# A change to a kernel

A Trainium2 kernel in Tile for eight cores. Each change is traced through the code before it is run; then its result is given, and at the end why.

## The inputs

From the reference program:

~~~python
D_MODEL = 1024
BATCH = 1
SEQ = 1024
DEPTH = 1
DEC_BATCH = 1
DEC_SEQ = 256
PAST_LEN = 128
GRID_W = 64
N_HEADS = 8
HEAD_DIM = 64
ATTN_WIDTH = N_HEADS * HEAD_DIM
CONV_WIDTH = D_MODEL - ATTN_WIDTH
WIN_H_MAX = 8
WIN_W = 16
Q_COL_BLOCK = 16
K_COL_BLOCK = Q_COL_BLOCK + WIN_W
D_FF = 2816
PROJ_WIDTH = 3 * ATTN_WIDTH + 3 * CONV_WIDTH + 2 * D_MODEL
DEEPNORM_ALPHA = (2 * DEPTH) ** 0.25
DEEPNORM_BETA = (8 * DEPTH) ** -0.25
LN_EPS = 1e-5
kernel_name = 'hybrid_natten_shortconv_deepnorm_encoder'
_first_inputs = setup_float32
_narrow_inputs = setup_float32
~~~

## The kernel

This version passes the check below. Lines that stand in the diff are not repeated here, as marked.

~~~python
import numpy as np
import concourse.bass as bass
from concourse import mybir
from concourse.masks import make_identity
BF = mybir.dt.bfloat16
F32 = mybir.dt.float32
OP = mybir.AluOpType
ACT = mybir.ActivationFunctionType
ALPHA = 2.0 ** 0.25
EPS = 1e-5
AXES = ("core_a", "core_b", "hbm")
# ... lines 12 to 17 stand in the diff
    }
def kernel(tc, ins, outs):
    nc = tc.nc
    pid = nc.partition_id()
    D = 1024
    KD = 8
    FF = 2816
    HT = 164
    xp = ins["x_prompt"][0]
    xs = ins["x_sample"][0]
    w_in = ins["w_in"][0]
    b_in = ins["b_in"][0]
    w_up = ins["ffn_w_up"][0]
    w_dn = ins["ffn_w_down"][0]
    qj = np.arange(64)
    js = np.clip(qj - 8, 0, 48)
    valid = (qj[None, :] >= js[:, None]) & (qj[None, :] < js[:, None] + 16)
# ... lines 35 to 42 stand in the diff
    edge_c = nc.inline_tensor(edge_np, "edge_mask")
    rpb_pad = nc.dram_tensor("rpb_pad", [64, 15, 128], BF)
    from contextlib import ExitStack
    with ExitStack() as es:
# ... lines 47 to 54 stand in the diff
        def shared(when, shape, dt, name):
            size = int(np.prod(shape[1:])) * (4 if dt == F32 else 2)
            off = cursor[when]
            cursor[when] = off + (size + 127) // 128 * 128
            return PE.tile(shape, dt, name=name, offset=off)
        def mm_bank():
            return PS.tile([128, 512], F32, name="mmb")
        def tr_bank(shape, dt):
            return PT.tile(shape, dt, name="trb")
        ident = P1.tile([128, 128], BF, name="ident")
# ... lines 65 to 96 stand in the diff
        rowload(rows[0], 120, 8, ins["ln1_b"][0])
        rowload(rows[0], 0, 44, ins["ffn_b_up"][0])
        rowload(rows[0], 44, 44, cw[0])
        rowload(rows[1], 0, 44, cw[1])
# ... lines 101 to 133 stand in the diff
            nc.sync.dma_start(out=w[:], in_=w_in_k[:, :, 3072 + s * 512:3072 + (s + 1) * 512])
            wg.append(w)
        wbr = []
        wba = ins["w_br_attn"][0].rearrange("(r p) c -> p r c", p=64)
        wbc = ins["w_br_conv"][0].rearrange("(r p) c -> p r c", p=64)
        for s in range(2):
            w = wslot([128, 8, 512])
            nc.sync.dma_start(out=w[0:64], in_=wba[:, :, s * 512:(s + 1) * 512])
            nc.sync.dma_start(out=w[64:128], in_=wbc[:, :, s * 512:(s + 1) * 512])
            wbr.append(w)
        wo = []
        w_o_k = ins["w_o"][0].rearrange("(k p) c -> p k c", p=128)
        for s in range(2):
            w = wslot([128, KD, 512])
            nc.sync.dma_start(out=w[:], in_=w_o_k[:, :, s * 512:(s + 1) * 512])
            wo.append(w)
        wu = []
        w_up_k = w_up.rearrange("(k p) c -> p k c", p=128)
        for s in range(11):
            w = wslot([128, KD, 512])
            nc.sync.dma_start(out=w[:, :, 0:256], in_=w_up_k[:, :, s * 256:(s + 1) * 256])
            nc.sync.dma_start(out=w[:, :, 256:512], in_=w_up_k[:, :, FF + s * 256:FF + (s + 1) * 256])
            wu.append(w)
        wd = []
        w_dn_k = w_dn.rearrange("(k p) c -> p k c", p=128)
        for s in range(6):
            n = 4 if s < 5 else 2
# ... lines 161 to 224 stand in the diff
        for base, offs in groups:
            tb = tr_bank([128, 8, 64], BF)
            for j, o in enumerate(offs):
                nc.tensor.transpose(tb[:, j, :], vT[:, o:o + 128], ident[0:64, 0:64])
            nc.vector.tensor_copy(Vn[:, base:base + len(offs), :], tb[:, 0:len(offs), :])
        send = P1.tile([128, 8, HT], BF, name="send")
        recv = P1.tile([128, 8, HT], BF, name="recv")
        nc.gpsimd.memset(send[:, 0, 0:1], 0.0)
# ... lines 233 to 272 stand in the diff
            s1 = PR.tile([128, 512], F32, name="s1")
            nm = st[:, 4 * n:4 * n + 1]
            nc.vector.tensor_tensor_reduce(s1[:, 0:nk], sb[:, 0:nk], table.rearrange("p a b -> p (a b)"),
                                           -1.0, 3e38, OP.add, OP.min, nm)
# ... lines 277 to 294 stand in the diff
                    elif win[h] % 2 == 0:
                        vi = win[h] // 2 + c
                    else:
                        vi = 8 + (win[h] - 1) // 2 + c
# ... lines 299 to 330 stand in the diff
        mT = shared("late", [128, KD, HT], BF, "mT")
        for m in range(8):
            pa = mm_bank()
            pc = mm_bank()
            w = wbr[m // 4]
            ms = slice((m % 4) * 128, (m % 4) * 128 + 128)
            for r in range(8):
                nc.tensor.matmul(pa[:, 0:HT], lhsT=w[0:64, r, ms], rhs=recv[0:64, r, :], start=r == 0, stop=r == 7)
                nc.tensor.matmul(pc[:, 0:HT], lhsT=w[64:128, r, ms], rhs=recv[64:128, r, :], start=r == 0, stop=r == 7)
            m1 = PR.tile([128, HT], F32, name="m1")
            m2 = PR.tile([128, HT], F32, name="m2")
# ... lines 342 to 491 stand in the diff
~~~

## The check

Each version is built for the chip and then run in the instruction-level simulator with its race detector on. The run must end, and the outputs must be finite and agree with the reference within bounds. A version can fail by a data race, a semaphore race, a deadlock, NaN or inf, wrong values, a read of memory that it has not written, or a refusal by the build. The simulator fills memory that was never written with NaN and refuses most reads of bytes that still belong to an earlier tile. Tile gives a tile its slot at its first write; tiles of one tag take their slots in the order in which the code first writes them, while other ready work may be reordered; a deadlock over slots is found when the kernel is built.

## Change 1, to the kernel above

~~~diff
--- before.py
+++ after.py
@@ -12,6 +12,8 @@
 NEG = -1e30
 def input_shard_spec():
     return {
+        "x_prompt": (None, AXES, None),
+        "x_sample": (None, AXES, None),
         "attn_rpb": (None, AXES, None, None),
         "sc_conv_w": (None, None, AXES),
         "sc_conv_b": (None, AXES),
@@ -35,8 +37,9 @@
     mask_np = np.where(valid, 0.0, NEG).astype(np.float32)
     mask_c = nc.inline_tensor(np.concatenate([mask_np, mask_np], 0), "attn_mask")
     pp = np.arange(128)
-    quad_c = nc.inline_tensor(
-        np.where(pp[:, None] % 32 == pp[None, :] % 32, 0.25, 0.0).astype(np.float32), "quad_mean")
+    tok_c = nc.inline_tensor(np.concatenate(
+        [np.where(pp[:, None] % t == pp[None, :] % t, t / 128.0, 0.0) for t in (64, 32)], 1).astype(np.float32),
+        "token_mean")
     edge_np = np.ones((8, 4), np.float32)
     edge_np[0, 0] = edge_np[0, 2] = 0.0
     edge_np[7, 1] = edge_np[7, 3] = 0.0
@@ -47,8 +50,8 @@
         P1 = es.enter_context(tc.sbuf_pool(name="p1", bufs=1))
         PE = es.enter_context(tc.sbuf_pool(name="pe", bufs=1))
         PW = es.enter_context(tc.sbuf_pool(name="pw", bufs=11))
-        PX = es.enter_context(tc.sbuf_pool(name="px", bufs=4))
         PR = es.enter_context(tc.sbuf_pool(name="pr", bufs=2))
+        PH = es.enter_context(tc.sbuf_pool(name="ph", bufs=3))
         PS = es.enter_context(tc.psum_pool(name="ps", bufs=5))
         PT = es.enter_context(tc.psum_pool(name="pt", bufs=3))
         cursor = {"early": 0, "late": 0}
@@ -65,32 +68,75 @@
         make_identity(nc, ident[:])
         ones = P1.tile([128, 128], BF, name="ones")
         nc.vector.memset(ones[:], 1.0 / D)
-        eps = P1.tile([128, 1], F32, name="eps")
-        nc.vector.memset(eps[:], EPS)
-        xnat = []
-        for t in range(10):
-            xt = PX.tile([128, D], BF, name="xnat")
-            src = xp[t * 128:(t + 1) * 128, :] if t < 8 else xs[(t - 8) * 128:(t - 7) * 128, :]
-            nc.sync.dma_start(out=xt[:], in_=src)
-            xnat.append(xt)
+        q = nc.gpsimd
+        def wslot(shape):
+            return PW.tile(shape, BF, name="wslot")
+        xpn = shared("early", [128, D], BF, "xpn")
+        xsn = shared("early", [32, D], BF, "xsn")
+        nc.sync.dma_start(out=xpn[:], in_=xp)
+        nc.sync.dma_start(out=xsn[:], in_=xs)
+        rA = shared("early", [128, 10, KD, 64], BF, "rA")
+        rB = shared("early", [128, 10, KD, 64], BF, "rB")
+        rS = shared("early", [128, 10, KD, 32], BF, "rS")
+        nc.vector.memset(rA[:, 9], 0.0)
+        nc.vector.memset(rB[:, 0], 0.0)
+        nc.vector.memset(rS[:, 0:10:9], 0.0)
+        rows = [shared("early", [128, 128], BF, f"rows{i}") for i in range(4)]
+        for r in rows[::-1]:
+            nc.vector.memset(r[:], 0.0)
+        rp = shared("early", [15, 128], BF, "rp")
+        nc.vector.memset(rp[:], 0.0)
+        Tn = shared("early", [128, 8, 64], BF, "Tn")
+        Ts = shared("early", [128, 16, 64], BF, "Ts")
+        nc.vector.memset(Ts[:], 0.0)
         wq = shared("early", [128, KD, 384], BF, "wq")
         w_in_k = w_in.rearrange("(k p) c -> p k c", p=128)
         order = [0, 5, 1, 3, 2, 4]
         for n, g in enumerate(order):
             nc.scalar.dma_start(out=wq[:, :, n * 64:(n + 1) * 64],
                                 in_=w_in_k[:, :, bass.ds(pid * 64 + g * 512, 64)])
-        rows = [shared("early", [128, 128], BF, f"rows{i}") for i in range(3)]
-        for r in rows:
-            nc.gpsimd.memset(r[:], 0.0)
-        q = nc.gpsimd
+        for n, g in enumerate(order):
+            nc.scalar.dma_start(out=rows[3][n // 2:n // 2 + 1, (n % 2) * 64:(n % 2) * 64 + 64],
+                                in_=b_in[bass.ds(pid * 64 + g * 512, 64)].unsqueeze(0))
+        cw = ins["ffn_conv_w"][0]
+        nc.sync.dma_start(out=rows[3][3:6, 64:128], in_=ins["sc_conv_w"][0])
+        nc.sync.dma_start(out=rows[3][6:7, 64:128], in_=ins["sc_conv_b"][:, :])
+        sxA = P1.tile([128, KD, 64], BF, name="sxA")
+        sxB = P1.tile([128, KD, 64], BF, name="sxB")
+        sxS = P1.tile([128, KD, 32], BF, name="sxS")
+        xo = P1.tile([128, KD, HT], BF, name="xo")
+        tb = tr_bank([128, KD, 128], BF)
+        for k in range(KD):
+            nc.tensor.transpose(tb[:, k, :], xpn[:, k * 128:(k + 1) * 128], ident[:])
+        nc.scalar.copy(sxA[:], tb[:, :, 0:64])
+        nc.vector.tensor_copy(sxB[:], tb[:, :, 64:128])
+        tbs = tr_bank([128, KD, 32], BF)
+        for k in range(KD):
+            nc.tensor.transpose(tbs[:, k, :], xsn[:, k * 128:(k + 1) * 128], ident[0:32, 0:32])
+        nc.vector.tensor_copy(sxS[:], tbs[:])
+        pieces = [(rA[:, 1:9], sxA), (rB[:, 1:9], sxB), (rS[:, 1:9], sxS)]
+        with tc.collective(replica_groups=[list(range(8))], shared_outs=[p_[0] for p_ in pieces], sems=3) as cc:
+            incs = [cc.remote_dma_broadcast_einops(d, s_[:], remote_sem=sem, repeat="R p k t -> S p R k t")
+                    for (d, s_), sem in zip(pieces, cc.sems)]
+            for (d, s_), sem, inc in zip(pieces, cc.sems, incs):
+                cc.wait_inc(sem, inc, acquire=[d])
+        nc.vector.tensor_copy(xo[:, :, 1:65], sxA[:])
+        nc.vector.tensor_copy(xo[:, :, 65:129], sxB[:])
+        nc.vector.tensor_copy(xo[:, :, 131:163], sxS[:])
+        maskt = shared("early", [128, 64], F32, "maskt")
+        q.dma_start(out=rp[:, 48:79], in_=ins["attn_rpb"][0, 0])
+        q.dma_start(out=maskt[:], in_=mask_c[:, :])
+        q.dma_start(out=rpb_pad[:, :, :].rearrange("q d c -> d q c"), in_=rp[:].unsqueeze(1).to_broadcast([15, 64, 128]))
+        def skew(d0, n):
+            return bass.AP(rpb_pad, 63 + d0 * 128, [[1919, 64], [128, n], [1, 64]])
+        q.dma_start(out=Tn[0:64], in_=skew(3, 8))
+        q.dma_start(out=Tn[64:128], in_=skew(3, 8))
+        q.dma_start(out=Ts[0:64, 0:15, :], in_=skew(0, 15))
+        q.dma_start(out=Ts[64:128, 1:16, :], in_=skew(0, 15))
+        nc.gpsimd.tensor_tensor(Tn[:], Tn[:], maskt[:].unsqueeze(1).to_broadcast([128, 8, 64]), OP.add)
+        nc.gpsimd.tensor_tensor(Ts[:], Ts[:], maskt[:].unsqueeze(1).to_broadcast([128, 16, 64]), OP.add)
         def rowload(tile, r0, n, src):
-            q.dma_start(out=tile[r0:r0 + n, :], in_=src.rearrange("(n c) -> n c", c=128))
-        cw = ins["ffn_conv_w"][0]
-        for n, g in enumerate(order):
-            q.dma_start(out=rows[1][88 + n // 2:89 + n // 2, (n % 2) * 64:(n % 2) * 64 + 64],
-                        in_=b_in[bass.ds(pid * 64 + g * 512, 64)].unsqueeze(0))
-        q.dma_start(out=rows[1][91:94, 64:128], in_=ins["sc_conv_w"][0])
-        q.dma_start(out=rows[1][94:95, 64:128], in_=ins["sc_conv_b"][:, :])
+            nc.sync.dma_start(out=tile[r0:r0 + n, :], in_=src.rearrange("(n c) -> n c", c=128))
         rowload(rows[0], 88, 16, b_in[3072:5120])
         rowload(rows[0], 104, 8, ins["b_o"][0])
         rowload(rows[0], 112, 8, ins["ln1_g"][0])
@@ -101,33 +147,6 @@
         rowload(rows[1], 44, 44, cw[2])
         rowload(rows[2], 0, 44, ins["ffn_conv_b"][0])
         rowload(rows[2], 44, 8, ins["ffn_b_down"][0])
-        rp = shared("early", [15, 128], BF, "rp")
-        nc.vector.memset(rp[:], 0.0)
-        q.dma_start(out=rp[:, 48:79], in_=ins["attn_rpb"][0, 0])
-        q.dma_start(out=rpb_pad[:, :, :].rearrange("q d c -> d q c"), in_=rp[:].unsqueeze(1).to_broadcast([15, 64, 128]))
-        maskt = shared("early", [128, 64], F32, "maskt")
-        q.dma_start(out=maskt[:], in_=mask_c[:, :])
-        Tn = shared("early", [128, 8, 64], BF, "Tn")
-        Ts = shared("early", [128, 16, 64], BF, "Ts")
-        nc.vector.memset(Ts[:], 0.0)
-        def skew(d0, n):
-            return bass.AP(rpb_pad, 63 + d0 * 128, [[1919, 64], [128, n], [1, 64]])
-        q.dma_start(out=Tn[0:64], in_=skew(3, 8))
-        q.dma_start(out=Tn[64:128], in_=skew(3, 8))
-        q.dma_start(out=Ts[0:64, 0:15, :], in_=skew(0, 15))
-        q.dma_start(out=Ts[64:128, 1:16, :], in_=skew(0, 15))
-        nc.gpsimd.tensor_tensor(Tn[:], Tn[:], maskt[:].unsqueeze(1).to_broadcast([128, 8, 64]), OP.add)
-        nc.gpsimd.tensor_tensor(Ts[:], Ts[:], maskt[:].unsqueeze(1).to_broadcast([128, 16, 64]), OP.add)
-        edge = P1.tile([128, 4], F32, name="edge")
-        q.dma_start(out=edge[:], in_=edge_c[bass.ds(pid, 1), :].to_broadcast([128, 4]))
-        quad = P1.tile([128, 128], F32, name="quad")
-        q.dma_start(out=quad[:], in_=quad_c[:, :])
-        g2p = P1.tile([128, D], BF, name="g2p")
-        b2p = P1.tile([128, D], BF, name="b2p")
-        g2s = P1.tile([128, 256], BF, name="g2s")
-        b2s = P1.tile([128, 256], BF, name="b2s")
-        def wslot(shape):
-            return PW.tile(shape, BF, name="wslot")
         wg = []
         for s in range(4):
             w = wslot([128, KD, 512])
@@ -161,64 +180,57 @@
             w = wslot([128, 4, D])
             nc.sync.dma_start(out=w[:, 0:n, :], in_=w_dn_k[:, 4 * s:4 * s + n, :])
             wd.append(w)
-        nc.sync.dma_start(out=g2p[:], in_=ins["ln2_g"][:, :].to_broadcast([128, D]))
-        nc.sync.dma_start(out=b2p[:], in_=ins["ln2_b"][:, :].to_broadcast([128, D]))
-        for t, src in ((g2s, ins["ln2_g"][:, :]), (b2s, ins["ln2_b"][:, :])):
-            for j in range(4):
-                nc.sync.dma_start(out=t[32 * j:32 * j + 32, :],
-                                  in_=src[:, 256 * j:256 * j + 256].to_broadcast([32, 256]))
-        XW = 1288
-        xT = shared("early", [128, KD, XW], BF, "xT")
-        for c0, n in ((0, 2), (1026, 2), (1284, 4)):
-            nc.vector.memset(xT[:, :, c0:c0 + n], 0.0)
-        def tcol(t):
-            return 2 + 128 * t if t < 8 else 1028 + 128 * (t - 8)
-        for t in range(10):
-            tb = tr_bank([128, KD, 128], BF)
-            for k in range(KD):
-                nc.tensor.transpose(tb[:, k, :], xnat[t][:, k * 128:(k + 1) * 128], ident[:])
-            dst = xT[:, :, tcol(t):tcol(t) + 128]
-            if t % 2 == 0:
-                nc.vector.tensor_copy(dst, tb[:])
-            else:
-                nc.scalar.copy(dst, tb[:])
-        cols = P1.tile([128, 384], F32, name="cols")
-        for i in range(3):
+        cols = P1.tile([128, 512], F32, name="cols")
+        def columns(i):
             tb = tr_bank([128, 128], BF)
             nc.tensor.transpose(tb[:], rows[i][:], ident[:])
             nc.vector.tensor_copy(cols[:, i * 128:(i + 1) * 128], tb[:])
+        columns(3)
         c_bup, c_w0, c_bg, c_bo, c_g1, c_b1 = 0, 44, 88, 104, 112, 120
-        c_w1, c_w2, c_qkv, c_sc = 128, 172, 216, 219
+        c_w1, c_w2, c_qkv, c_sc = 128, 172, 384, 387
         c_cb, c_bd = 256, 300
         def col(c):
             return cols[:, c:c + 1]
-        xo = P1.tile([128, KD, HT], BF, name="xo")
-        pv = nc.vector.partition_id()
-        nc.vector.tensor_copy(xo[:, :, 0:130], xT[:, :, bass.ds(pv * 128 + 1, 130)])
-        nc.vector.tensor_copy(xo[:, :, 130:164], xT[:, :, bass.ds(pv * 32 + 1027, 34)])
         qsc = P1.tile([128, 2], F32, name="qsc")
         nc.vector.memset(qsc[0:64, 0:1], 0.125)
         nc.vector.memset(qsc[64:128, 0:1], 1.0)
         nc.vector.tensor_tensor(qsc[:, 1:2], col(c_qkv), qsc[:, 0:1], OP.mult)
         NT = 1280
         qkv = [shared("early", [128, NT], BF, f"qkv{i}") for i in range(3)]
+        z = shared("early", [128, 1284], BF, "z")
+        za = shared("early", [128, 1284], BF, "za")
+        for c0 in (0, 1025, 1026, 1283):
+            nc.gpsimd.memset(z[64:128, c0:c0 + 1], 0.0)
+        def part(ap, c):
+            if c == 2:
+                return ap[:, 1024:1280].rearrange("p (r t) -> p r t", t=32)
+            return ap[:, 0:1024].rearrange("p (r h t) -> p r h t", h=2, t=64)[:, :, c, :]
         for c in range(3):
+            src = (rA, rB, rS)[c]
             n = 512 if c < 2 else 256
-            x0 = 2 + 512 * c if c < 2 else 1028
             for i in range(3):
                 pb = mm_bank()
                 for k in range(KD):
                     nc.tensor.matmul(pb[:, 0:n], lhsT=wq[:, k, i * 128:(i + 1) * 128],
-                                     rhs=xT[:, k, x0:x0 + n], start=k == 0, stop=k == KD - 1)
-                dst = qkv[i][:, 512 * c:512 * c + n]
+                                     rhs=src[:, 1:9, k, :], start=k == 0, stop=k == KD - 1)
+                dst = part(qkv[i], c)
+                sp = pb[:, 0:n].rearrange("p (r t) -> p r t", r=8)
                 if i == 0:
-                    nc.scalar.activation(dst, pb[:, 0:n], ACT.Identity, bias=qsc[:, 1:2], scale=qsc[:, 0:1])
+                    nc.scalar.activation(dst, sp, ACT.Identity, bias=qsc[:, 1:2], scale=qsc[:, 0:1])
                 elif i == 1:
-                    nc.vector.tensor_scalar(dst, pb[:, 0:n], col(c_qkv + 1), None, OP.add)
+                    nc.vector.tensor_scalar(dst, sp, col(c_qkv + 1), None, OP.add)
                 else:
-                    nc.scalar.activation(dst, pb[:, 0:n], ACT.Identity, bias=col(c_qkv + 2))
+                    nc.scalar.activation(dst, sp, ACT.Identity, bias=col(c_qkv + 2))
+            if c == 1:
+                nc.vector.tensor_tensor(z[64:128, 1:1025], qkv[0][64:128, 0:1024], qkv[1][64:128, 0:1024], OP.mult)
+        nc.vector.tensor_tensor(z[64:128, 1027:1283], qkv[0][64:128, 1024:1280], qkv[1][64:128, 1024:1280], OP.mult)
         qT, kT, vT = (t[0:64] for t in qkv)
-        gcT, uT, gbT = (t[64:128] for t in qkv)
+        gbT = qkv[2][64:128]
+        pv = nc.vector.partition_id()
+        nc.vector.tensor_copy(xo[:, :, 0:1], rB[:, bass.ds(pv, 1), :, 63:64].rearrange("p r k t -> p (r k) t"))
+        nc.vector.tensor_copy(xo[:, :, 129:130], rA[:, bass.ds(pv + 2, 1), :, 0:1].rearrange("p r k t -> p (r k) t"))
+        nc.vector.tensor_copy(xo[:, :, 130:131], rS[:, bass.ds(pv, 1), :, 31:32].rearrange("p r k t -> p (r k) t"))
+        nc.vector.tensor_copy(xo[:, :, 163:164], rS[:, bass.ds(pv + 2, 1), :, 0:1].rearrange("p r k t -> p (r k) t"))
         Vn = shared("early", [128, 17, 64], BF, "Vn")
         groups = [(0, [128 * j for j in range(8)]), (8, [128 * j + 64 for j in range(7)]),
                   (15, [1024, 1152])]
@@ -233,40 +245,57 @@
         nc.gpsimd.memset(send[:, 7, 129:130], 0.0)
         nc.gpsimd.memset(send[:, 0, 130:131], 0.0)
         nc.gpsimd.memset(send[:, 7, 163:164], 0.0)
-        z = shared("early", [128, 1284], BF, "z")
-        za = shared("early", [128, 1284], BF, "za")
-        for c0 in (0, 1025, 1026, 1283):
-            nc.gpsimd.memset(z[64:128, c0:c0 + 1], 0.0)
-        nc.vector.tensor_tensor(z[64:128, 1:1025], gcT[:, 0:1024], uT[:, 0:1024], OP.mult)
-        nc.vector.tensor_tensor(z[64:128, 1027:1283], gcT[:, 1024:1280], uT[:, 1024:1280], OP.mult)
         cs = lambda i: cols[64:128, c_sc + i:c_sc + i + 1]
-        nc.vector.tensor_scalar(za[64:128, 1:1283], z[64:128, 1:1283], cs(1), cs(3), OP.mult, OP.add)
-        nc.vector.scalar_tensor_tensor(za[64:128, 1:1283], z[64:128, 0:1282], cs(0), za[64:128, 1:1283], OP.mult, OP.add)
-        nc.vector.scalar_tensor_tensor(za[64:128, 1:1283], z[64:128, 2:1284], cs(2), za[64:128, 1:1283], OP.mult, OP.add)
-        nc.vector.tensor_tensor(send[64:128, :, 1:129], za[64:128, 1:1025].rearrange("p (s t) -> p s t", t=128),
-                                gbT[:, 0:1024].rearrange("p (s t) -> p s t", t=128), OP.mult)
-        nc.vector.tensor_tensor(send[64:128, :, 131:163], za[64:128, 1027:1283].rearrange("p (s t) -> p s t", t=32),
-                                gbT[:, 1024:1280].rearrange("p (s t) -> p s t", t=32), OP.mult)
-        def halos(p0):
+        zb, ze = z[64:128], za[64:128, 1:1283]
+        gp_ = nc.gpsimd
+        gp_.tensor_scalar(ze, zb[:, 1:1283], cs(1), cs(3), OP.mult, OP.add)
+        zt = shared("early", [128, 1284], BF, "zt")[64:128, 1:1283]
+        for tap in (0, 2):
+            gp_.tensor_scalar(zt, zb[:, tap:tap + 1282], cs(tap), None, OP.mult)
+            gp_.tensor_tensor(ze, ze, zt, OP.add)
+        gp_.tensor_tensor(send[64:128, :, 1:129], za[64:128, 1:1025].rearrange("p (s t) -> p s t", t=128),
+                          gbT[:, 0:1024].rearrange("p (s t) -> p s t", t=128), OP.mult)
+        gp_.tensor_tensor(send[64:128, :, 131:163], za[64:128, 1027:1283].rearrange("p (s t) -> p s t", t=32),
+                          gbT[:, 1024:1280].rearrange("p (s t) -> p s t", t=32), OP.mult)
+        def halos(eng, p0):
             s = send[p0:p0 + 64]
-            nc.vector.tensor_copy(s[:, 0:7, 129:130], s[:, 1:8, 1:2])
-            nc.vector.tensor_copy(s[:, 1:8, 0:1], s[:, 0:7, 128:129])
-            nc.vector.tensor_copy(s[:, 0:7, 163:164], s[:, 1:8, 131:132])
-            nc.vector.tensor_copy(s[:, 1:8, 130:131], s[:, 0:7, 162:163])
-        halos(64)
+            eng.tensor_copy(s[:, 0:7, 129:130], s[:, 1:8, 1:2])
+            eng.tensor_copy(s[:, 1:8, 0:1], s[:, 0:7, 128:129])
+            eng.tensor_copy(s[:, 0:7, 163:164], s[:, 1:8, 131:132])
+            eng.tensor_copy(s[:, 1:8, 130:131], s[:, 0:7, 162:163])
+        halos(gp_, 64)
         st = P1.tile([128, 40], F32, name="st")
-        def attend(n, rows_i, prompt):
+        for i in (0, 1, 2):
+            columns(i)
+        gh = P1.tile([128, 16], F32, name="gh")
+        nc.vector.tensor_scalar(gh[:], cols[:, c_bg:c_bg + 16], 0.5, None, OP.mult)
+        tg = P1.tile([128, 16, HT], F32, name="tg")
+        gates = iter(range(16))
+        def gate():
+            m = next(gates, None)
+            if m is None:
+                return
+            pb = mm_bank()
+            w = wg[m // 4]
+            for k in range(KD):
+                nc.tensor.matmul(pb[:, 0:HT], lhsT=w[:, k, (m % 4) * 128:(m % 4) * 128 + 128],
+                                 rhs=xo[:, k, :], start=k == 0, stop=k == KD - 1)
+            nc.scalar.activation(tg[:, m, :], pb[:, 0:HT], ACT.Tanh, bias=gh[:, m:m + 1], scale=0.5)
+        blocks = [(r, r + 1, True) for r in range(0, 16, 2)] + [(r, r + 1, False) for r in range(0, 4, 2)]
+        state = {}
+        def scores(n):
+            i0, i1, prompt = blocks[n]
             nk = 512 if prompt else 256
-            win = [min(max(i - 4, 0), 8) if prompt else 0 for i in rows_i]
+            win = [min(max(i - 4, 0), 8) if prompt else 0 for i in (i0, i1)]
             tb0 = 0 if prompt else 1024
-            bases = [w - i + 7 for w, i in zip(win, rows_i)]
+            bases = [w - i + 7 for w, i in zip(win, (i0, i1))]
             if bases[0] == bases[1]:
                 assert bases[0] == 3
                 table = Tn[:, 0:nk // 64, :]
             else:
                 table = Ts[:, bases[0]:bases[0] + nk // 64, :]
             sb = mm_bank()
-            for h, i in enumerate(rows_i):
+            for h, i in enumerate((i0, i1)):
                 k0 = tb0 + 64 * win[h]
                 nc.tensor.matmul(sb[64 * h:64 * h + 64, 0:nk], lhsT=qT[:, tb0 + 64 * i:tb0 + 64 * i + 64],
                                  rhs=kT[:, k0:k0 + nk], start=True, stop=True)
@@ -277,18 +306,28 @@
             pr = PR.tile([128, 512], BF, name="pr")
             sm = st[:, 4 * n + 1:4 * n + 2]
             nc.scalar.activation(pr[:, 0:nk], s1[:, 0:nk], ACT.Exp, bias=nm, scale=-1.0, accum_out=sm)
+            state[n] = (win, nk, pr, sm)
+        def normed(n):
+            win, nk, pr, sm = state[n]
             rs = st[:, 4 * n + 2:4 * n + 3]
             nc.vector.reciprocal(rs, sm)
             pn = PR.tile([128, 512], BF, name="pn")
             nc.vector.tensor_scalar(pn[:, 0:nk], pr[:, 0:nk], rs, None, OP.mult)
+            state[n] = (win, nk, pn)
+        def turned(n):
+            win, nk, pn = state[n]
             tb = tr_bank([128, 4, 128], BF)
             nch = nk // 128
             for c in range(nch):
                 nc.tensor.transpose(tb[:, c, :], pn[:, c * 128:(c + 1) * 128], ident[:])
             pT = PR.tile([128, 4, 128], BF, name="pT")
             nc.vector.tensor_copy(pT[:, 0:nch, :], tb[:, 0:nch, :])
+            state[n] = (win, nch, pT)
+        def values(n):
+            win, nch, pT = state.pop(n)
+            i0, i1, prompt = blocks[n]
             yb = tr_bank([64, 128], F32)
-            for h, i in enumerate(rows_i):
+            for h in range(2):
                 for c in range(nch):
                     if not prompt:
                         vi = 15 + c
@@ -299,32 +338,41 @@
                     nc.tensor.matmul(yb[:, 64 * h:64 * h + 64], lhsT=Vn[:, vi, :],
                                      rhs=pT[:, c, 64 * h:64 * h + 64], start=c == 0, stop=c == nch - 1)
             if prompt:
-                nc.scalar.copy(send[0:64, rows_i[0] // 2, 1:129], yb[:])
+                nc.scalar.copy(send[0:64, i0 // 2, 1:129], yb[:])
             else:
-                s0 = 4 * (rows_i[0] // 2)
+                s0 = 4 * (i0 // 2)
                 nc.scalar.copy(send[0:64, s0:s0 + 4, 131:163], yb[:].rearrange("p (s t) -> p s t", t=32))
-        n = 0
-        for p in range(8):
-            attend(n, (2 * p, 2 * p + 1), True)
-            n += 1
-        for p in range(2):
-            attend(n, (2 * p, 2 * p + 1), False)
-            n += 1
-        halos(0)
+        nb = len(blocks)
+        for i in range(nb + 2):
+            if i < nb:
+                scores(i)
+            if i >= 1:
+                gate()
+            if 1 <= i <= nb:
+                normed(i - 1)
+                turned(i - 1)
+            if i < 4:
+                gate()
+            if i >= 2:
+                values(i - 2)
+        halos(nc.vector, 0)
         with tc.collective(replica_groups=[list(range(8))], shared_outs=[recv[:]], sems=1) as cc:
             (rsem,) = cc.sems
             inc = cc.remote_dma_broadcast_einops(recv[:], send[:], remote_sem=rsem, rearrange="R p S t -> S p R t")
             cc.wait_inc(rsem, inc, acquire=[recv[:]])
-        gh = P1.tile([128, 16], F32, name="gh")
-        nc.vector.tensor_scalar(gh[:], cols[:, c_bg:c_bg + 16], 0.5, None, OP.mult)
-        tg = P1.tile([128, 16, HT], F32, name="tg")
-        for m in range(16):
-            pb = mm_bank()
-            w = wg[m // 4]
-            for k in range(KD):
-                nc.tensor.matmul(pb[:, 0:HT], lhsT=w[:, k, (m % 4) * 128:(m % 4) * 128 + 128],
-                                 rhs=xo[:, k, :], start=k == 0, stop=k == KD - 1)
-            nc.scalar.activation(tg[:, m, :], pb[:, 0:HT], ACT.Tanh, bias=gh[:, m:m + 1], scale=0.5)
+        for _ in range(16):
+            gate()
+        edge = P1.tile([128, 4], F32, name="edge")
+        q.dma_start(out=edge[:], in_=edge_c[bass.ds(pid, 1), :].to_broadcast([128, 4]))
+        tok = P1.tile([128, 256], F32, name="tok")
+        q.dma_start(out=tok[:], in_=tok_c[:, :])
+        g2 = [P1.tile([128, n], BF, name=f"g2{n}") for n in (512, 256)]
+        b2 = [P1.tile([128, n], BF, name=f"b2{n}") for n in (512, 256)]
+        for ts, src in ((g2, ins["ln2_g"][:, :]), (b2, ins["ln2_b"][:, :])):
+            for t, n in zip(ts, (512, 256)):
+                tk = n // 8
+                for j in range(D // n):
+                    q.dma_start(out=t[tk * j:tk * j + tk, :], in_=src[:, n * j:n * j + n].to_broadcast([tk, n]))
         xa = P1.tile([128, KD, HT], F32, name="xa")
         for k in range(KD):
             nc.gpsimd.tensor_scalar(xa[:, k, :], xo[:, k, :], ALPHA, col(c_bo + k), OP.mult, OP.add)
@@ -342,150 +390,176 @@
             nc.vector.scalar_tensor_tensor(m1[:], tg[:, m, :], 1.0, pa[:, 0:HT], OP.add, OP.mult)
             nc.vector.scalar_tensor_tensor(m2[:], tg[:, 8 + m, :], 1.0, pc[:, 0:HT], OP.add, OP.mult)
             nc.gpsimd.tensor_tensor(mT[:, m, :], m1[:], m2[:], OP.add)
-        y = shared("late", [128, KD, HT], F32, "y")
-        yb16 = shared("late", [128, KD, HT], BF, "yb16")
+        y = shared("late", [128, KD, HT], BF, "y")
         ysq = shared("late", [128, KD, HT], BF, "ysq")
-        for m in range(8):
+        pm = tr_bank([128, 512], F32)
+        pq = tr_bank([128, 512], F32)
+        dummy = P1.tile([128, 1], F32, name="dummy")
+        nc.scalar.activation(dummy[:], gh[:, 0:1], ACT.Gelu_apprx_tanh)
+        def mixed(pb, m):
+            nc.vector.scalar_tensor_tensor(y[:, m, :], pb[:, 0:HT], 0.5, xa[:, m, :], OP.mult, OP.add)
+            nc.scalar.activation(ysq[:, m, :], y[:, m, :], ACT.Square)
+        def stats(k):
+            nc.tensor.matmul(pm[:, 0:HT], lhsT=ones[:], rhs=y[:, k, :], start=k == 0, stop=k == KD - 1)
+            nc.tensor.matmul(pq[:, 0:HT], lhsT=ones[:], rhs=ysq[:, k, :], start=k == 0, stop=k == KD - 1)
+        pbs = [mm_bank() for _ in range(4)]
+        for k in range(KD):
+            for m in range(4):
+                nc.tensor.matmul(pbs[m][:, 0:HT], lhsT=wo[0][:, k, m * 128:m * 128 + 128],
+                                 rhs=mT[:, k, :], start=k == 0, stop=k == KD - 1)
+        for m in range(4):
+            mixed(pbs[m], m)
+        for m in range(4, 8):
             pb = mm_bank()
-            w = wo[m // 4]
             for k in range(KD):
-                nc.tensor.matmul(pb[:, 0:HT], lhsT=w[:, k, (m % 4) * 128:(m % 4) * 128 + 128],
+                nc.tensor.matmul(pb[:, 0:HT], lhsT=wo[1][:, k, (m % 4) * 128:(m % 4) * 128 + 128],
                                  rhs=mT[:, k, :], start=k == 0, stop=k == KD - 1)
-            nc.vector.scalar_tensor_tensor(y[:, m, :], pb[:, 0:HT], 0.5, xa[:, m, :], OP.mult, OP.add)
-            nc.gpsimd.tensor_copy(yb16[:, m, :], y[:, m, :])
-            nc.scalar.activation(ysq[:, m, :], y[:, m, :], ACT.Square)
-        pm = mm_bank()
-        pq = mm_bank()
-        for k in range(KD):
-            nc.tensor.matmul(pm[:, 0:HT], lhsT=ones[:], rhs=yb16[:, k, :], start=k == 0, stop=k == KD - 1)
-        for k in range(KD):
-            nc.tensor.matmul(pq[:, 0:HT], lhsT=ones[:], rhs=ysq[:, k, :], start=k == 0, stop=k == KD - 1)
-        mean = shared("late", [128, HT], F32, "mean")
+            mixed(pb, m)
+            if m >= 5:
+                for k in range(2 * (m - 5), 2 * (m - 4)):
+                    stats(k)
+        stats(6)
+        stats(7)
+        msq = shared("late", [128, HT], F32, "msq")
         var = shared("late", [128, HT], F32, "var")
-        rstd = shared("late", [128, HT], F32, "rstd")
-        nc.vector.tensor_copy(mean[:], pm[:, 0:HT])
-        nc.vector.tensor_tensor(var[:], mean[:], mean[:], OP.mult)
-        nc.vector.tensor_tensor(var[:], pq[:, 0:HT], var[:], OP.subtract)
-        nc.vector.tensor_scalar(var[:], var[:], 0.0, None, OP.max)
-        nc.scalar.activation(var[:], var[:], ACT.Sqrt, bias=eps[:])
-        nc.vector.reciprocal(rstd[:], var[:])
-        ag = P1.tile([128, 16], F32, name="ag")
-        nc.gpsimd.tensor_scalar(ag[:, 0:8], cols[:, c_g1:c_g1 + 8], ALPHA, None, OP.mult)
-        nc.gpsimd.tensor_scalar(ag[:, 8:16], cols[:, c_b1:c_b1 + 8], ALPHA, None, OP.mult)
-        nc.gpsimd.tensor_tensor(ag[:, 8:16], ag[:, 8:16], cols[:, c_bd:c_bd + 8], OP.add)
+        rstd = shared("late", [128, HT], BF, "rstd")
+        nmr = shared("late", [128, HT], BF, "nmr")
+        nc.scalar.activation(msq[:], pm[:, 0:HT], ACT.Square)
+        nc.vector.scalar_tensor_tensor(var[:], pq[:, 0:HT], EPS, msq[:], OP.add, OP.subtract)
+        gp_.tensor_scalar(rstd[:], var[:], EPS, -0.5, OP.max, OP.pow)
+        nc.vector.tensor_tensor(nmr[:], pm[:, 0:HT], rstd[:], OP.mult)
         x1 = shared("late", [128, KD, HT], BF, "x1")
         xa1 = shared("late", [128, KD, HT], BF, "xa1")
-        nc.vector.tensor_tensor(y[:], y[:], mean[:].unsqueeze(1).to_broadcast([128, KD, HT]), OP.subtract)
-        nc.vector.tensor_tensor(y[:], y[:], rstd[:].unsqueeze(1).to_broadcast([128, KD, HT]), OP.mult)
         for k in range(KD):
-            if k % 2:
-                nc.vector.tensor_scalar(x1[:, k, :], y[:, k, :], col(c_g1 + k), col(c_b1 + k), OP.mult, OP.add)
-            else:
-                nc.scalar.activation(x1[:, k, :], y[:, k, :], ACT.Identity, bias=col(c_b1 + k), scale=col(c_g1 + k))
+            nc.vector.tensor_tensor(y[:, k, :], y[:, k, :], rstd[:], OP.mult)
+            nc.vector.tensor_tensor(y[:, k, :], y[:, k, :], nmr[:], OP.subtract)
+            nc.scalar.activation(x1[:, k, :], y[:, k, :], ACT.Identity, bias=col(c_b1 + k), scale=col(c_g1 + k))
+            gp_.tensor_tensor(x1[:, k, 129:131], x1[:, k, 129:131], edge[:, 1:3], OP.mult)
+            gp_.tensor_tensor(x1[:, k, 0:164:163], x1[:, k, 0:164:163], edge[:, 0:4:3], OP.mult)
+        bup = cols[:, c_bup:c_bup + 44]
+        w0 = cols[:, c_w0:c_w0 + 44]
+        w2 = cols[:, c_w2:c_w2 + 44]
+        cbias = P1.tile([128, 3, 44], F32, name="cbias")
+        ed = P1.tile([128, 44, 4], F32, name="ed")
+        ag = P1.tile([128, 16], F32, name="ag")
+        em = P1.tile([128, 4], F32, name="em")
+        def conv_constants():
+            gp_.tensor_tensor(cbias[:, 0, :], bup, w0, OP.mult)
+            gp_.tensor_tensor(cbias[:, 1, :], bup, w2, OP.mult)
+            gp_.tensor_tensor(cbias[:, 2, :], bup, cols[:, c_w1:c_w1 + 44], OP.mult)
+            gp_.tensor_tensor(cbias[:, 2, :], cbias[:, 2, :], cols[:, c_cb:c_cb + 44], OP.add)
+            for i in range(2):
+                gp_.tensor_tensor(cbias[:, 2, :], cbias[:, 2, :], cbias[:, i, :], OP.add)
+            gp_.tensor_scalar(em[:], edge[:], -1.0, 1.0, OP.mult, OP.add)
+            for i, side in ((0, 0), (1, 1), (2, 0), (3, 1)):
+                gp_.tensor_scalar(ed[:, :, i], cbias[:, side, :], em[:, i:i + 1], None, OP.mult)
+            gp_.tensor_scalar(ag[:, 0:8], cols[:, c_g1:c_g1 + 8], ALPHA, None, OP.mult)
+            gp_.tensor_scalar(ag[:, 8:16], cols[:, c_b1:c_b1 + 8], ALPHA, None, OP.mult)
+            gp_.tensor_tensor(ag[:, 8:16], ag[:, 8:16], cols[:, c_bd:c_bd + 8], OP.add)
+        hT = shared("late", [128, 22, 162], BF, "hT")
+        live = {}
+        def up(m, banks, outer=None):
+            w, mi = wu[m // 2], m % 2
+            for gv in range(2):
+                for k in range(KD) if outer is None else [outer]:
+                    nc.tensor.matmul(banks[gv], lhsT=w[:, k, gv * 256 + mi * 128:gv * 256 + mi * 128 + 128],
+                                     rhs=x1[:, k, :], start=k == 0, stop=k == KD - 1)
+        def taps(m, banks):
+            ac = PH.tile([128, 2, 162], BF, name="ac")
+            u0 = PR.tile([128, 2, 162], BF, name="u0")
+            u1 = PR.tile([128, 2, 162], BF, name="u1")
+            for gv in range(2):
+                c = m + 22 * gv
+                nc.scalar.activation(u0[:, gv, :], banks[gv][:, 0:162], ACT.Copy, scale=col(c_w0 + c))
+                nc.scalar.activation(u1[:, gv, :], banks[gv][:, 1:163], ACT.Identity,
+                                     bias=cbias[:, 2, c:c + 1], scale=col(c_w1 + c))
+            nc.vector.tensor_tensor(ac[:], u0[:], u1[:], OP.add)
+            e = ed[:, m:m + 23:22, :]
+            for c0, st_, e0 in ((0, 130, 0), (127, 34, 1)):
+                sl = ac[:, :, c0:c0 + st_ + 1:st_]
+                gp_.tensor_tensor(sl, sl, e[:, :, e0:4:2], OP.subtract)
+            live[m] = (banks, ac)
+        def last_tap(m):
+            banks, ac = live[m]
+            h = PH.tile([128, 2, 162], BF, name="hh")
+            for gv in range(2):
+                nc.vector.scalar_tensor_tensor(h[:, gv, :], banks[gv][:, 2:164], col(c_w2 + m + 22 * gv), ac[:, gv, :],
+                                               OP.mult, OP.add)
+            live[m] = h
+        def glu(m):
+            h = live.pop(m)
+            gl = PR.tile([128, 162], BF, name="gl")
+            nc.scalar.activation(gl[:], h[:, 0, :], ACT.Gelu_apprx_tanh)
+            gp_.tensor_tensor(hT[:, m, :], gl[:], h[:, 1, :], OP.mult)
+        conv_constants()
+        first = [[mm_bank()[:, 0:HT] for _ in range(2)] for _ in range(2)]
         for k in range(KD):
-            nc.gpsimd.tensor_scalar(xa1[:, k, :], y[:, k, :], ag[:, k:k + 1], ag[:, 8 + k:9 + k], OP.mult, OP.add)
-        w1b = P1.tile([128, 44], F32, name="w1b")
-        nc.gpsimd.tensor_tensor(w1b[:], cols[:, c_bup:c_bup + 44], cols[:, c_w1:c_w1 + 44], OP.mult)
-        nc.gpsimd.tensor_tensor(w1b[:], w1b[:], cols[:, c_cb:c_cb + 44], OP.add)
-        hT = shared("late", [128, 22, 162], BF, "hT")
-        for s in range(11):
-            u = PR.tile([128, 4, HT], BF, name="u")
-            ac = PR.tile([128, 4, 162], F32, name="ac")
-            for mi in range(2):
-                m = 2 * s + mi
-                for gv in range(2):
-                    c = m + 22 * gv
-                    pb = mm_bank()
-                    for k in range(KD):
-                        nc.tensor.matmul(pb[:, 0:HT],
-                                         lhsT=wu[s][:, k, gv * 256 + mi * 128:gv * 256 + mi * 128 + 128],
-                                         rhs=x1[:, k, :], start=k == 0, stop=k == KD - 1)
-                    nc.scalar.activation(u[:, 2 * mi + gv, :], pb[:, 0:HT], ACT.Identity, bias=col(c_bup + c))
-                    nc.scalar.activation(ac[:, 2 * mi + gv, :], pb[:, 1:163], ACT.Identity,
-                                         bias=w1b[:, c:c + 1], scale=col(c_w1 + c))
-            nc.vector.tensor_tensor(u[:, :, 129:131], u[:, :, 129:131],
-                                    edge[:, 1:3].unsqueeze(1).to_broadcast([128, 4, 2]), OP.mult)
-            nc.vector.tensor_tensor(u[:, :, 0:164:163], u[:, :, 0:164:163],
-                                    edge[:, 0:4:3].unsqueeze(1).to_broadcast([128, 4, 2]), OP.mult)
-            for mi in range(2):
-                m = 2 * s + mi
-                hv = []
-                for gv in range(2):
-                    c = m + 22 * gv
-                    i = 2 * mi + gv
-                    t1 = PR.tile([128, 162], F32, name=f"cv{gv}")
-                    h = PR.tile([128, 162], BF, name=f"hh{gv}")
-                    nc.vector.scalar_tensor_tensor(t1[:], u[:, i, 0:162], col(c_w0 + c), ac[:, i, :], OP.mult, OP.add)
-                    nc.vector.scalar_tensor_tensor(h[:], u[:, i, 2:164], col(c_w2 + c), t1[:], OP.mult, OP.add)
-                    hv.append(h)
-                gl = PR.tile([128, 162], BF, name="gl")
-                nc.scalar.activation(gl[:], hv[0][:], ACT.Gelu_apprx_tanh)
-                nc.vector.tensor_tensor(hT[:, m, :], gl[:], hv[1][:], OP.mult)
-        dp = [tr_bank([128, 512], F32) for _ in range(2)]
-        dsm = tr_bank([128, 256], F32)
-        for k in range(KD):
-            nc.tensor.matmul(dp[k // 4][:, (k % 4) * 128:(k % 4) * 128 + 128], lhsT=xa1[:, k, 1:129], rhs=ident[:],
-                             start=k % 4 == 0, stop=False)
-        for k in range(KD):
-            j = k // 2
-            nc.tensor.matmul(dsm[32 * j:32 * j + 32, (k % 2) * 128:(k % 2) * 128 + 128], lhsT=xa1[:, k, 131:163],
-                             rhs=ident[:], start=k % 2 == 0, stop=False, tile_position=(0, 32 * j))
-        for s in range(6):
-            kk = range(4 * s, 4 * s + (4 if s < 5 else 2))
-            for k in kk:
-                for hf in range(2):
-                    nc.tensor.matmul(dp[hf][:], lhsT=hT[:, k, 0:128], rhs=wd[s][:, k % 4, hf * 512:(hf + 1) * 512],
-                                     start=False, stop=k == 21)
-            for k in kk:
-                for j in range(4):
-                    nc.tensor.matmul(dsm[32 * j:32 * j + 32, :], lhsT=hT[:, k, 130:162],
-                                     rhs=wd[s][:, k % 4, j * 256:(j + 1) * 256],
-                                     start=False, stop=k == 21, tile_position=(0, 32 * j))
-        bs = P1.tile([128, 3, 6], F32, name="bs")
-        mv = P1.tile([128, 8], F32, name="mv")
-        for hf in range(2):
-            nc.vector.bn_stats(bs[:, hf, :], dp[hf][:])
-        nc.vector.bn_stats(bs[:, 2, :], dsm[:])
-        nc.vector.bn_aggr(mv[:, 0:2], bs[:, 0:2, :].rearrange("p a b -> p (a b)"))
-        nc.vector.bn_aggr(mv[:, 2:4], bs[:, 2, :])
-        sq = P1.tile([128, 4], F32, name="sq")
-        nc.vector.tensor_copy(sq[:, 0:1], mv[:, 2:3])
-        nc.vector.scalar_tensor_tensor(sq[:, 1:2], mv[:, 2:3], mv[:, 2:3], mv[:, 3:4], OP.mult, OP.add)
-        pst = mm_bank()
-        nc.tensor.matmul(pst[:, 0:2], lhsT=quad[:], rhs=sq[:, 0:2], start=True, stop=True)
-        nc.vector.tensor_copy(mv[:, 2:4], pst[:, 0:2])
-        nc.vector.tensor_tensor(sq[:, 2:3], mv[:, 2:3], mv[:, 2:3], OP.mult)
-        nc.vector.tensor_tensor(mv[:, 3:4], mv[:, 3:4], sq[:, 2:3], OP.subtract)
-        rs2 = P1.tile([128, 4], F32, name="rs2")
-        nc.scalar.activation(rs2[:, 0:2], mv[:, 1:4:2], ACT.Sqrt, bias=eps[:])
-        nc.vector.reciprocal(rs2[:, 0:2], rs2[:, 0:2])
-        nc.vector.tensor_tensor(rs2[:, 2:4], mv[:, 0:4:2], rs2[:, 0:2], OP.mult)
-        nc.vector.tensor_scalar(rs2[:, 2:4], rs2[:, 2:4], -1.0, None, OP.mult)
-        op = shared("late", [128, D], BF, "op")
-        osm = shared("late", [128, 256], BF, "osm")
-        gp = [wslot([128, 8, 512]) for _ in range(2)]
-        gs = shared("late", [128, 8, 256], BF, "gs")
-        for hf in range(2):
-            hs = slice(hf * 512, hf * 512 + 512)
-            t1 = PR.tile([128, 512], BF, name="lnp")
-            nc.scalar.activation(t1[:], dp[hf][:], ACT.Identity, bias=rs2[:, 2:3], scale=rs2[:, 0:1])
-            nc.vector.tensor_tensor(t1[:], t1[:], g2p[:, hs], OP.mult)
-            nc.vector.tensor_tensor(op[:, hs], t1[:], b2p[:, hs], OP.add)
-        t1 = PR.tile([128, 256], BF, name="lns")
-        nc.scalar.activation(t1[:], dsm[:], ACT.Identity, bias=rs2[:, 3:4], scale=rs2[:, 1:2])
-        nc.vector.tensor_tensor(t1[:], t1[:], g2s[:], OP.mult)
-        nc.vector.tensor_tensor(osm[:], t1[:], b2s[:], OP.add)
-        with tc.collective(replica_groups=[list(range(8))], shared_outs=[gp[0][:], gp[1][:], gs[:]], sems=1) as cc:
-            (gsem,) = cc.sems
-            inc = cc.remote_dma_broadcast_einops(gs[:], osm[:], remote_sem=gsem, repeat="R p c -> S p R c")
-            for hf in range(2):
-                inc += cc.remote_dma_broadcast_einops(gp[hf][:], op[:, hf * 512:hf * 512 + 512], remote_sem=gsem,
-                                                      repeat="R p c -> S p R c")
-            cc.wait_inc(gsem, inc, acquire=[gp[0][:], gp[1][:], gs[:]])
-        o0 = outs[0][0].rearrange("(r p) c -> p r c", p=128)
-        for hf in range(2):
-            for r in range(0, 8, 4):
-                nc.sync.dma_start(out=o0[:, r:r + 4, hf * 512:hf * 512 + 512], in_=gp[hf][:, r:r + 4, :])
+            for m in range(2):
+                up(m, first[m], k)
+        for m in range(22 + 2):
+            if m < 22:
+                if m < 2:
+                    banks = first[m]
+                else:
+                    b = mm_bank()
+                    banks = [b[:, 0:HT], b[:, 256:256 + HT]]
+                    up(m, banks)
+                taps(m, banks)
+            if 1 <= m < 23:
+                last_tap(m - 1)
+            if m >= 2:
+                glu(m - 2)
+            if m == 3:
+                for k in range(KD):
+                    gp_.tensor_scalar(xa1[:, k, :], y[:, k, :], ag[:, k:k + 1], ag[:, 8 + k:9 + k], OP.mult, OP.add)
+        o0 = outs[0][0].rearrange("(r b t) c -> t r b c", b=2, t=64)
         o1 = outs[1][0].rearrange("(r t) c -> t r c", t=32)
-        for j in range(4):
-            nc.scalar.dma_start(out=o1[:, :, j * 256:(j + 1) * 256], in_=gs[32 * j:32 * j + 32, :, :])
+        groups = [(0, 64, 512, 0), (64, 64, 512, 0), (130, 32, 256, 1)]
+        accs = []
+        for t0, tk, n, v in groups:
+            acc = tr_bank([128, n], F32)
+            per = n // 128
+            for k in range(KD):
+                j = k // per
+                nc.tensor.matmul(acc[tk * j:tk * j + tk, (k % per) * 128:(k % per) * 128 + 128],
+                                 lhsT=xa1[:, k, t0 + 1:t0 + 1 + tk], rhs=ident[:],
+                                 start=k % per == 0, stop=False, tile_position=(0, tk * j))
+            accs.append(acc)
+        outp = []
+        for gi, (t0, tk, n, v) in enumerate(groups):
+            acc = accs[gi]
+            for k in range(22):
+                for j in range(D // n):
+                    nc.tensor.matmul(acc[tk * j:tk * j + tk, :], lhsT=hT[:, k, t0:t0 + tk],
+                                     rhs=wd[k // 4][:, k % 4, j * n:(j + 1) * n],
+                                     start=False, stop=k == 21, tile_position=(0, tk * j))
+            bs = PR.tile([128, 6], F32, name="bs")
+            mv = PR.tile([128, 2], F32, name="mv")
+            sq = PR.tile([128, 8], F32, name="sq")
+            nc.vector.bn_stats(bs[:], acc[:])
+            nc.vector.bn_aggr(mv[:], bs[:])
+            nc.vector.scalar_tensor_tensor(mv[:, 1:2], mv[:, 0:1], mv[:, 0:1], mv[:, 1:2], OP.mult, OP.add)
+            pst = mm_bank()
+            nc.tensor.matmul(pst[:, 0:2], lhsT=tok[:, 128 * v:128 * v + 128], rhs=mv[:], start=True, stop=True)
+            nc.vector.tensor_copy(sq[:, 0:2], pst[:, 0:2])
+            nc.vector.scalar_tensor_tensor(sq[:, 2:3], sq[:, 0:1], sq[:, 0:1], sq[:, 1:2], OP.mult, OP.subtract)
+            nc.vector.tensor_scalar(sq[:, 3:4], sq[:, 2:3], -1.0, EPS, OP.mult, OP.add)
+            gp_.tensor_scalar(sq[:, 4:5], sq[:, 3:4], EPS, -0.5, OP.max, OP.pow)
+            nc.vector.scalar_tensor_tensor(sq[:, 5:6], sq[:, 0:1], -1.0, sq[:, 4:5], OP.mult, OP.mult)
+            t1 = PR.tile([128, n], BF, name=f"ln{n}")
+            nc.scalar.activation(t1[:], acc[:], ACT.Identity, bias=sq[:, 5:6], scale=sq[:, 4:5])
+            nc.vector.tensor_tensor(t1[:], t1[:], g2[v][:], OP.mult)
+            o = PR.tile([128, n], BF, name=f"o{n}")
+            nc.vector.tensor_tensor(o[:], t1[:], b2[v][:], OP.add)
+            outp.append((o, wslot([128, 8, n])))
+        with tc.collective(replica_groups=[list(range(8))], shared_outs=[g_[:] for _, g_ in outp], sems=3) as cc:
+            incs = [cc.remote_dma_broadcast_einops(g_[:], o[:], remote_sem=sem, repeat="R p c -> S p R c")
+                    for (o, g_), sem in zip(outp, cc.sems)]
+            for (o, g_), sem, inc in zip(outp, cc.sems, incs):
+                cc.wait_inc(sem, inc, acquire=[g_[:]])
+        for gi, (t0, tk, n, v) in enumerate(groups):
+            g_ = outp[gi][1]
+            for j in range(D // n):
+                cs_ = slice(j * n, j * n + n)
+                dst = o1[:, :, cs_] if v else o0[:, :, gi, cs_]
+                (nc.sync if j % 2 else nc.scalar).dma_start(out=dst, in_=g_[tk * j:tk * j + tk])
~~~

### Trace

1. The hunks in order.
- `input_shard_spec`: shards `x_prompt` and `x_sample` by tokens, 128 and 32 per core.
- `tok_c`: replaces `quad_c`.
- Pools: PX goes, PH (bufs=3) comes.
- Front: own-token transposes, a three-piece gather into `rA/rB/rS`, `rows[3]`; row loads move from gpsimd to sync.
- Projection: reads gathered pieces; `xo` is assembled from pieces.
- Short convolution and its halos: move to gpsimd.
- Attention: pipelined in four phases with gates between.
- Mixing, norm: bf16 `y`, interleaved stats, `OP.pow`.
- FFN: masks `x1`, folds biases into `cbias`/`ed`.
- Tail: three token groups, three gathers with three semaphores.

2. Does the gather place tokens correctly? `pieces` writes slots 1 to 8 of each buffer; slot r+1 holds core r. `rA[:, 9]`, `rB[:, 0]` and `rS[:, 0:10:9]` are memset. `xo` column 0 on core p is token 128p-1, the last of half B of core p-1: slot p, index 63, as `rB[:, bass.ds(pv, 1), :, 63:64]` reads. Column 129 is slot p+2 of `rA`, index 0. On core 0 the left read is the zero slot, and on core 7 the right is slot 9, zero. The sample columns 130 and 163 follow the same rule. Columns 1-64, 65-128 and 131-162 come from `sxA/sxB/sxS`, so all 164 are written. Merging `(r k)` is regular: 512 = 8*64, and 256 = 8*32 for `rS`.

3. Projection order: `src[:, 1:9, k, :]` yields (r, t). `part` maps c=0 and c=1 to h=0 and h=1 of r*128+h*64+t; c=2 maps to 1024+32r+t. N is 512 or 256, within one 2 KiB bank. The rhs is 8x64 against a flat 512-column output; element counts agree.

4. Columns: six bias strips fill rows 0-2 of `rows[3]`, so `c_qkv = 384`; conv weights at rows 3-5 give 387-389 and the bias 390 = `cs(3)`, in partitions 64-127 after the transpose. `columns(3)` runs before `qsc`, and `columns(0..2)` before `gh`. Could a sync load require a cast, which the Trainium skill's DMA page allows only from GpSimd? Weights and the ln2 vectors already went into bf16 tiles by sync. The dtype of the other vectors is not printed; nothing shown makes it differ.

5. Space, in bytes per partition with 128-byte rounding.
- PE early: xpn and xsn 4096; rA, rB, rS 25600; rows 1024; rp 256; Tn 1024; Ts 2048; wq 6144; maskt 256; qkv 7680; z, za, zt 8064; Vn 2176; sum 58368. Late reaches about 22912, inside it.
- PW: 11*8192 = 90112.
- P1: ident and ones 512, sx 2560, xo 2688, cols 2048, qsc 128, send and recv 5376, st and gh 384, tg 10496, edge and tok 1152, g2 and b2 3072, xa 5248, dummy 128, cbias 640, ed 768, ag and em 256; sum 35456.
- PR: 2*12032 = 24064. PH: 4608.

The total is 212608 against about 212,800 (about 208 KiB on the SBUF page): about 200 bytes spare. With 32-byte rounding it is 209664. It fits either way, narrowly.

6. Short convolution: `z` columns 0, 1025, 1026, 1283 are memset and 1-1024, 1027-1282 written, so taps 0 and 2 read only written bytes. `za` is read at 1-1024 and 1027-1282, inside `ze`. All gpsimd operands are SBUF, same partitions.

7. Attention slots. At trip i, `scores(i)` takes `pr` of block i; with two slots it needs `pr` of i-2, read by `normed(i-2)` at trip i-1. `turned(i-1)` takes `pT`, needing the one read by `values(i-3)` at trip i-1. Trip 0 does scores(0) and a gate, trip 5 scores(5), normed(4), values(3), trip 11 values(9). Gates: 11 plus 4 makes 15, and the later loop issues the last. No circular wait.

8. Mixing: four banks in `pbs` plus one `pb` makes five; m=5 waits for `mixed(pbs[0], 0)`, already issued. `pm` and `pq` are separate PT tiles. Stats at m=5,6,7 cover k=0..5, then 6 and 7: eight each. `var` takes one PSUM input and SBUF `msq`; clamped at EPS before the power, so no NaN.

9. FFN banks: `first` holds four banks, m=2 takes the fifth, m=3 waits on `last_tap(0)` at trip 1. From m=2 both halves share one bank at columns 0 and 256 (end 420). Does the second `start` destroy the first sum? Group gv=0 ends before gv=1 starts, and the PSUM page says the flag clears bits, not data. Closed.

10. Edge bias: masked `x1` gives zero products at columns 0, 129, 130, 163. `cbias[:, 2]` adds bup*(w0+w1+w2)+cb everywhere. Output 0 and 130 lose em[0], em[2] times bup*w0; `0:131:130` with `0:4:2` matches. Outputs 127 and 161 lose the w2 term: `127:162:34` with `1:4:2`. For m=21 the slice `21:44:22` gives 21 and 43. `ac` and `hh` live under three trips, within bufs=3.

11. Tail: for tk=64, `start` at k=0 and k=4 clears quadrants 0-1 and 2-3 apart; other column blocks find clear bits and overwrite. For tk=32, each j has its own quadrant. Three accs fill PT's three slots, after `pm`/`pq`. Token averaging weights 64/128 and 32/128 match two and four partition groups. `sq[3]` is variance plus EPS. Both `o512` tiles live to the gather, with two buffers. Final layout: partition tk*j+t holds columns n*j onward, as `dst` takes; `gi` picks half b.

12. Synchronisation of the gathers: each piece has its own semaphore from `cc.sems` and a `wait_inc` with its own `acquire`. Late tiles overlay `rA`/`rB` only after the projection and `xo` reads in program order. `wslot` tiles 26-28 need only slots of weights already consumed.

13. Weighing: no step ended in a fault. The riskiest access is the gathered edge read in `xo`, closed by the memsets of slots 0 and 9 and the per-piece `wait_inc`. Remaining doubts are the narrow space margin, the operand forms of `OP.pow` and the strided rhs, and bf16 rounding of `y`. The forecast is a pass.

Verdict before the run: it passes the check (chance of passing: 77 in 100).

### Result

The version was refused by the build.

~~~text
AssertionError: tensor_scalar on nc.gpsimd: op0=max and op1=pow must each be one of bypass, add, subtract, mult, max, min, is_equal, is_gt, is_ge, is_le, is_lt, the Pool engine's TENSOR_SCALAR op set (neuron-cc: NCC_IXCG966 "Instruction engine check failed (Pool)"; a bit-vector op pair is a Vector-engine-only form there, NCC_IBIR766). not_equal and the bit-vector ops run on nc.vector.tensor_scalar; divide, pow, mod and abs_max on neither engine's tensor_scalar
~~~

## Trying a fix

The message refuses a `tensor_scalar` on `nc.gpsimd` whose op0 is `max` and op1 is `pow`: `pow` is outside Pool's `tensor_scalar` op set, and it runs on neither engine's `tensor_scalar`. The change wrote that pair twice, through `gp_`, which is `nc.gpsimd`. The first is `gp_.tensor_scalar(rstd[:], var[:], EPS, -0.5, OP.max, OP.pow)`; the second, in the tail, makes `sq[:, 4:5]` from `sq[:, 3:4]`. Moving them to `nc.vector` would meet the same limit. A repair can supply 1/sqrt(max(v, EPS)) from legal instructions: a Vector `max`, a Scalar `Sqrt` and a Vector `reciprocal`, the latter two already used for this before the change. EPS is already inside both `var` and `sq[:, 3:4]`, so `Sqrt` needs no bias and the removed `eps` tile stays removed. The other printed `gp_.tensor_scalar` calls use only `mult` and `add`.

~~~diff
--- before.py
+++ after.py
@@ -427,5 +427,8 @@
         nc.scalar.activation(msq[:], pm[:, 0:HT], ACT.Square)
         nc.vector.scalar_tensor_tensor(var[:], pq[:, 0:HT], EPS, msq[:], OP.add, OP.subtract)
-        gp_.tensor_scalar(rstd[:], var[:], EPS, -0.5, OP.max, OP.pow)
+        nc.vector.tensor_scalar(var[:], var[:], EPS, None, OP.max)
+        nc.scalar.activation(var[:], var[:], ACT.Sqrt)
+        nc.vector.reciprocal(var[:], var[:])
+        nc.vector.tensor_copy(rstd[:], var[:])
         nc.vector.tensor_tensor(nmr[:], pm[:, 0:HT], rstd[:], OP.mult)
         x1 = shared("late", [128, KD, HT], BF, "x1")
@@ -545,5 +548,7 @@
             nc.vector.scalar_tensor_tensor(sq[:, 2:3], sq[:, 0:1], sq[:, 0:1], sq[:, 1:2], OP.mult, OP.subtract)
             nc.vector.tensor_scalar(sq[:, 3:4], sq[:, 2:3], -1.0, EPS, OP.mult, OP.add)
-            gp_.tensor_scalar(sq[:, 4:5], sq[:, 3:4], EPS, -0.5, OP.max, OP.pow)
+            nc.vector.tensor_scalar(sq[:, 3:4], sq[:, 3:4], EPS, None, OP.max)
+            nc.scalar.activation(sq[:, 4:5], sq[:, 3:4], ACT.Sqrt)
+            nc.vector.reciprocal(sq[:, 4:5], sq[:, 4:5])
             nc.vector.scalar_tensor_tensor(sq[:, 5:6], sq[:, 0:1], -1.0, sq[:, 4:5], OP.mult, OP.mult)
             t1 = PR.tile([128, n], BF, name=f"ln{n}")
~~~

Both `pow` calls are gone, and every replacement form, including the in-place reciprocal, stood in the kernel before the change. The clamp keeps the root's input positive, so no NaN arises. No tile is added, so the space total does not move. The refused call came before the FFN and the tail, so a fault there may still be hidden, and the space margin of about 200 bytes and the bf16 `y` remain open. A pass is somewhat likelier than not. Chance of passing: 66 in 100.

The patched version passed the check.

The run confirms that the build accepts both inverse roots and that the values stay within bounds; it was not on a chip. The patch cures the fault. It gives up the power on Pool, and `Sqrt` now follows the `dummy` activation that readies `Gelu_apprx_tanh`. The forecast's "every replacement form" is too wide: before the change `Sqrt` had `bias=eps[:]`. Neither hunk was tested alone.

## Why change 1 failed

Each op of a Pool `tensor_scalar` must be in that engine's set for the instruction, and moving the call to Vector does not admit a power. The rule comes from the message. Before the change both norms took the root with a Scalar `Sqrt` and a Vector `reciprocal`, so neither asked for the power. The first-norm line is likely the one refused, since it is traced earlier; the tail line holds the same pair.

On a chip. The build refuses this version, so no program exists and nothing reaches a chip.

The trace in hindsight. Step 8 went wrong. It reached the first line and wrote "clamped at EPS before the power, so no NaN", which tests the value and not whether the op pair is legal on `nc.gpsimd`. Step 11 passed over the second such line without naming it. Step 13 listed "the operand forms of `OP.pow`" as a doubt and still forecast a pass.

The replaced code pointed to the place: the printed lines of the version before the change hold no `OP.pow`, so the op was new, and on a new engine for this arithmetic. The printed code alone does not give Pool's list; the message does.

Step 5 gives its PR and PH totals without their terms, but its sums hold on a recount: P1 comes to 35456, PR to 2*12032 and the whole to 212608. The refusal does not turn on space, and the patched version, which adds no tile, passed.

To carry over. When a change moves arithmetic to `nc.gpsimd` or brings in an ALU op that the passing lines do not use, check the op against that engine and that instruction form: here `pow` is refused in `tensor_scalar`, while `ACT.Sqrt` followed by `nc.vector.reciprocal` is accepted.
